# A change to a kernel

A Trainium2 kernel in raw Bass. Each change is traced through the code before it is run; then its result is given, and at the end why.

## The inputs

From the reference program:

~~~python
D_MODEL = 1024
BATCH = 1
SEQ = 256
DEPTH = 1
HEAD_DIM = 64
A_GROUPS = 4
A_WIDTH = A_GROUPS * HEAD_DIM
CHUNK = 128
B_HEADS = 6
B_WIDTH = B_HEADS * HEAD_DIM
DIL_PAIRS = ((128, 1), (512, 4), (2048, 16))
C_HEADS_PER_GROUP = 2
C_GROUPS = len(DIL_PAIRS)
C_HEADS = C_GROUPS * C_HEADS_PER_GROUP
C_WIDTH = C_HEADS * HEAD_DIM
C_DILATIONS = tuple(d for (w, d) in DIL_PAIRS for _ in range(C_HEADS_PER_GROUP))
N_OFFSETS = DIL_PAIRS[0][0] // DIL_PAIRS[0][1] + 1
MIX_WIDTH = A_WIDTH + B_WIDTH + C_WIDTH
IN_WIDTH = 2 * A_WIDTH + 3 * B_WIDTH + 3 * C_WIDTH
Q_BLOCK = 128
D_FF = 2816
CONV_WIDTH = 3
ROPE_THETA = 10000.0
EPS = 1e-6
N_MOD = 6
DEPTH_2 = 2
GRID_W = 64
N_HEADS = 16
N_KV_HEADS = 4
HEAD_DIM_2 = D_MODEL // N_HEADS
GROUP = N_HEADS // N_KV_HEADS
ATTN_QKV = N_HEADS * HEAD_DIM_2 + 2 * N_KV_HEADS * HEAD_DIM_2
GLA_HEADS = 4
GLA_DK = D_MODEL // 2 // GLA_HEADS
GLA_DV = D_MODEL // GLA_HEADS
GLA_QK = GLA_HEADS * GLA_DK
GLA_V = GLA_HEADS * GLA_DV
def setup_inputs(seed=0):
    out = dict(first_inputs(seed))
    for name, value in second_inputs(seed + 1).items():
        if name != "x":
            out[name + "_2"] = value
    return out
def setup_inputs(seed=0):
    import zlib
    import numpy as np
    out = dict(_drawn_inputs(seed))
    spreads = {}
    factors = {'g_sgu': 3.627,
     'conv_b': 2.971,
     'attn_q_norm_2': 8.0,
     'attn_k_norm_2': 6.744,
     'gla_b_gate_2': 3.091,
     'gla_out_norm_2': 3.114}
    for name, (base, spread) in spreads.items():
        noise = np.random.default_rng([zlib.crc32(name.encode()), seed]).standard_normal(out[name].shape)
        drawn = base * np.exp(spread * noise) if base else spread * noise
        out[name] = __import__('jax').numpy.asarray(drawn.astype(out[name].dtype))
    for name, factor in factors.items():
        out[name] = (out[name] * factor).astype(out[name].dtype)
    return out
~~~

## The kernel

This version passes the check below. Parts that the changes do not touch are left out, as marked.

~~~python
from contextlib import ExitStack
import numpy as np
import concourse.bass as bass
from concourse import mybir
ALU = mybir.AluOpType
ACT = mybir.ActivationFunctionType
AX = mybir.AxisListType
F32 = mybir.dt.float32
F32R = mybir.dt.float32r
P = 128
D = 1024
S = 256
KT = D // P
# ... lines 14 to 20 left out
CHUNK = KT * S
RAW_SLOTS = 4
# ... lines 23 to 25 left out
IN_BANKS = range(3)
MAGIC = 12582912.0
TWO_PI = (6.28125, 0.0019350051879882812, 3.0199159819e-07)
PI_BELOW = 3.1415925
# ... lines 30 to 35 stand in the diff
GLA = [12, 0, 1, 2, 3, 4, 5, 6, 7, 8, 9, 10, 11]
CONST_W = {
    "ident": P, "ones": P, "inv_freq": 1, "eps": 1, "one": 1, "ada_pick": 2, "ada_all": 1, "rope_swap": P, "tail": P, "tail_all": P, "before": P, "window": 3 * SP3, "upto": P,
    "axial_cos": S, "axial_sin": S, "head_mean": P,
# ... lines 40 to 87 left out
    out["after"], out["twice"] = np.tile(k > q, (1, TT)), np.tile(1.0 + (k == q), (1, TT))
# ... lines 89 to 97 left out
def weight_stream():
    ada = [("ada", p, q) for p in range(2, 6) for q in range(4)]
# ... lines 100 to 118 left out
STREAM = weight_stream()
LOAD_OF = {key: n for n, key in enumerate(STREAM)}
SPLITS = [key for key in STREAM if key[0] != "ada"]
SPLIT_OF = {key: n for n, key in enumerate(SPLITS)}
def schedule():
    ada = [("ada", p, q) for p in range(2, 6) for q in range(4)]
    s = [("setup",), ("ada", 1, 0), ("ada", 1, 1), ("turn_x",), ("rows", 1), ("ada", 1, 2), ("root", 0), ("ada", 1, 3),
         ("quarters", 0), ("mod", 1), ("gains", 0), ("total", 0), ("shift", 0), ("normed", 0), ("round", 0),
         ("shift", 1), ("round_low", 0), ("mod", 0, 0), ("first", 0), ("shift", 2), ("in_part", 0), ("shift", 3), ("in_part", 1),
         ("mod", 0, 1), ("first", 1), ("in_part", 2), ("in_part", 3)]
    extra = {0: [("angles",)], 1: [("rope", 0), ("rope", 1)], 2: [("rope", 2), ("rope", 3)], 3: [("rope", 4), ("rope", 5), ("w_sp",)],
             4: [("win_a", 0), ("win_a", 1), ("rows", 2), ("rows", 3), ("rows", 4)],
             5: [("win_a", 2)],
             6: [("win_a", 3), ("stick_a", 0), ("stick_a", 1)],
             7: [("win_a", 4), ("win_a", 5), ("v_norm",), ("stick_b", 0), ("stick_b", 1)],
             8: [("gate_mix",), ("stick_a", 2), ("stick_a", 3)],
# ... lines 135 to 148 stand in the diff
        s += [("ff_up", i)] if i < FF_STEPS else []
        s += [("mod", 5), ("gains", 3)] if i == 1 else []
        s += [("down", "down", i - 1)] if i > 0 else []
    s += [("add_down", "down"), ("unscaled", 3)] + [("squares", 2, n) for n in range(4)]
    s += [("qkv", 0), ("quarters", 2), ("qkv", 1, 0), ("sums",), ("qkv", 1, 1), ("k_a", 0), ("k_a", 1),
# ... lines 154 to 159 left out
          ("qkv", 5, 1), ("q_a", 7), ("att_o", 2), ("att_b", 3), ("q_turn", 6), ("att_scale", 4), ("split", 4, 0), ("split", 4, 1), ("att_y", 2), ("reserve", 4), ("att_a", 5), ("att_exps", 5), ("q_b", 3), ("q_turn", 7),
# ... lines 161 to 202 left out
def build(nc, a, out, known):
    marks, banks, counts, sems = {}, {}, {}, {}
    ctx = ExitStack()
    with ctx:
# ... lines 207 to 212 left out
        def mark(name, *event, by=1):
            counts[name] = counts.get(name, 0) + by
            assert (name, *event) not in marks, (name, event)
            marks[(name, *event)] = (name, counts[name])
            return sem(name), by
# ... lines 218 to 220 left out
        def at(*event):
            name, value = (event[0], 1) if known is None else known[0][event]
            return sem(name), value
        raw = sb("raw", [P, RAW_SLOTS, CHUNK])
# ... lines 225 to 229 left out
        mod = sb("mod", [P, 48])
        gain = sb("gain", [P, 4, KT])
        c_rep = sb("c_rep", [P, KT, 32])
        ada = sb("ada", [P, 2, D])
# ... lines 234 to 253 left out
        def cst(name):
            o, w = CONST_AT[name]
            return const[:, o:o + w]
        def col(name, i=0, n=1):
            return cols[:, COL_AT[name] + i:COL_AT[name] + i + n]
# ... lines 259 to 266 left out
        def take(pe, *job):
            if job[0] == "in":
                b = IN_BANKS[ring["chunks"] % len(IN_BANKS)]
                ring["chunks"] += 1
            else:
                b = ring["set"][ring["n"] % len(ring["set"])]
                ring["n"] += 1
            if b in ring["last"]:
                pe.wait_ge(*evacuated(*ring["last"][b]))
            ring["last"][b] = job
            banks[job] = b
            return psum[b]
        def bank(*job):
            return psum[0 if known is None else known[1][job]]
# ... lines 281 to 321 left out
        def wview(buf, slot, kt):
            return buf[:, slot, :].rearrange("p (k c) -> p k c", k=kt)
# ... lines 324 to 331 left out
        def landed(n):
            return at(f"raw_landed{n % RAW_SLOTS}", n)
        block = ctx.enter_context(nc.Block())
        @block.sync
        def _(sp):
# ... lines 337 to 394 left out
            def load_const(part):
                o, n = CONST_PARTS[part]
                sp.dma_start(const[:, o:o + n], a["const"][:, o:o + n]).then_inc(*mark(f"{part}_landed", 0, by=16))
            def load_rest():
                sp.dma_start(pos_i[:, :], a["positions"].broadcast_to([P, S])).then_inc(*mark("pos_landed", 0, by=16))
                load_const("rope_const")
            def load_mixers():
                load_const("more_const")
                sp.dma_start(w_sp_r, a["w_sp"][0].rearrange("g t s -> t g s")).then_inc(*mark("w_sp_landed", 0, by=16))
            def load_b_sp():
                for g in range(4):
                    sp.dma_start(b_sp_b[64 * (g % 2):64 * (g % 2) + 64, g // 2, :],
                                 a["b_sp"][0, g:g + 1, :].broadcast_to([64, P])).then_inc(*mark("b_sp_landed", g, by=16))
            between = {LOAD_OF[("ada", 1, 3)]: lambda: load_rows(1), LOAD_OF[("in", 1)] + 1: load_rest, LOAD_OF[("in", 2)] + 1: load_mixers,
                       LOAD_OF[("in", 3)]: lambda: load_rows(2), LOAD_OF[("in", 3)] + 1: lambda: load_rows(3),
                       LOAD_OF[("in", 4)]: lambda: load_rows(4), LOAD_OF[("in", 5)]: load_b_sp,
                       LOAD_OF[("gate", 4)]: lambda: load_const("late_const")}
            load_rows(0)
            load_const("const")
            for n, key in enumerate(STREAM):
                if n in between:
                    between[n]()
                if n >= RAW_SLOTS:
                    old = STREAM[n - RAW_SLOTS]
                    if old[0] == "ada":
                        sp.wait_ge(*at("ada_added", *old[1:]))
                    else:
                        sp.wait_ge(*at("w_lo", SPLIT_OF[old]))
                slot = n % RAW_SLOTS
                if key[0] == "wo":
                    t, c0 = key[1] // 2, 512 * (key[1] % 2)
                    w = a["attn_w_o_2"][0][:, c0:c0 + 512].rearrange("(t e j p) c -> t e p j c", t=2, e=2, j=4)
                    for e in range(2):
                        event = (n,) if e else (n, "part", e)
                        sp.dma_start(wview(raw, slot, 4)[HD * e:HD * e + HD, :, :], w[t, e])\
# ... lines 430 to 432 left out
                for j, (c0, src) in enumerate(parts):
                    dst = wview(raw, slot, kt)[:, :, c0:c0 + src.shape[2]]
                    event = (n,) if j == len(parts) - 1 else (n, "part", j)
                    sp.dma_start(dst, src).then_inc(*mark(f"raw_landed{slot}", *event, by=16))
            for t in range(TT):
                sp.wait_ge(*at("y_right", t))
                sp.dma_start(out[0, t * P:(t + 1) * P, 512:D], y_rows[:, t, 512:D])\
                    .then_inc(*mark("out_landed", t, by=16))
            sp.wait_ge(*at("out_landed", TT - 1))
            sp.wait_ge(*at("out_left_landed", TT - 1))
        @block.scalar
        def _(act):
            done = {"hi": 0}
            def weights_upto(n):
                while done["hi"] <= min(n, len(SPLITS) - 1):
                    m = done["hi"]
                    r = LOAD_OF[SPLITS[m]]
                    act.wait_ge(*landed(r))
                    if m >= SPLIT_SLOTS:
                        act.wait_ge(*at("chunk_used", m - SPLIT_SLOTS))
                    act.activation(chunk(w_hi, m % SPLIT_SLOTS, SPLITS[m]), chunk_raw(r % RAW_SLOTS, SPLITS[m]),
                                   ACT.Copy).then_inc(*mark("w_hi", m))
# ... lines 455 to 457 left out
            def high(idx, k, src, func=ACT.Copy, **kw):
# ... lines 459 to 469 left out
                act.activation(tiles(idx, k)[0], src, func, **kw).then_inc(*mark("high", idx, k))
            def split(idx, k):
# ... lines 472 to 481 left out
            def quarters(i):
                act.wait_ge(*at("job", "quarter", i))
                n = 2 if i == 2 else 1
                act.activation(work[:, 0:n, :].rearrange("p n s -> p (n s)"), bank("quarter", i)[:, 0:n * S], ACT.Copy)\
                    .then_inc(*mark("act_read", "quarter", i))
# ... lines 487 to 498 left out
            def total(i):
                act.wait_ge(*at("job", "sum", i))
                act.activation(rstd[:, :], bank("sum", i)[:, 0:S], ACT.Ln, scale=1.0 / (32 * D), bias=cst("eps"))\
                    .then_inc(*mark("act_read", "sum", i))
                act.wait_ge(*at("act_read", "sum", i))
                act.activation(rstd[:, :], rstd[:, :], ACT.Exp, scale=-0.5).then_inc(*mark("rstd", i))
            def copy(job, dst, func=ACT.Copy, **kw):
                act.wait_ge(*at("job", *job))
                act.activation(dst, bank(*job)[:, 0:S], func, **kw).then_inc(*mark("act_read", *job))
            def setup():
                act.dma_start(x_rows, a["x"][0].rearrange("(t p) c -> p t c", p=P)).then_inc(*mark("x_landed", 0, by=16))
                act.wait_ge(*at("cols", 0))
                act.activation(c_rep[:, :, :], col("c", 0, KT).rearrange("p (k o) -> p k o", o=1).broadcast_to([P, KT, 32]),
# ... lines 512 to 518 stand in the diff
                    act.activation(ada[:, p % 2, 0:512], bank("ada", p)[:, :], ACT.Copy).then_inc(*mark("act_read", "ada", p))
            def shift(c):
                if c % 2 == 1:
                    act.wait_ge(*at("ada_added", 0, c))
# ... lines 523 to 528 stand in the diff
                    act.activation(x_t[:, 2 * j:2 * j + 2, :], bank("x", j)[:, :].rearrange("p (k s) -> p k s", k=2),
                                   ACT.Copy).then_inc(*mark("act_read", "x", j))
                    for k in (2 * j, 2 * j + 1):
                        same(("x_new", 0, k), ("act_read", "x", j))
            def angles():
# ... lines 534 to 536 left out
            def root(i):
# ... lines 538 to 542 left out
            def round_first(n):
                weights_upto(n)
            def first(c):
                act.wait_ge(*at("dve_read", "mod", 0, c))
                for k in range(4 * c, 4 * c + 4):
                    act.wait_ge(*at("normed", 0, k))
                    high(0, k, y_t[:, k, :], ACT.Identity, bias=mod[:, k:k + 1])
            def scaled(i):
                for k in range(KT):
                    act.wait_ge(*at("normed", i, k))
# ... lines 553 to 584 left out
            def stick_a(h):
# ... lines 586 to 590 left out
                act.activation(stick(h), stick(h), ACT.Ln, bias=cst("one")).then_inc(*mark("stick_act", h, 2))
            def stick_b(h):
                act.wait_ge(*at("stick_tail", h))
                act.activation(stick(h), bank("stick", h)[:, 0:SP3], ACT.Exp).then_inc(*mark("act_read", "stick", h))
# ... lines 595 to 605 left out
            def win_c(h):
                act.wait_ge(*at("job", "win_t", h))
                act.activation(win_pt(h), bank("win_t", h)[:, 0:SP3], ACT.Copy).then_inc(*mark("act_read", "win_t", h))
            def project(kind, n):
                ahead((kind, n))
            def ff_up(i):
                if i == 1:
                    act.wait_ge(*at("ada_added", 5, 3))
# ... lines 614 to 650 left out
            def q_a(t):
# ... lines 652 to 660 left out
                act.activation(q_sq[:, t % 2, :], bank(*job)[:, 0:S], ACT.Square).then_inc(*mark("act_read", *job))
# ... lines 662 to 664 left out
            def k_b(t):
                act.wait_ge(*at("job", "k_mean", t))
                act.activation(k_rms[:, t, :], bank("k_mean", t)[:, 0:S], ACT.Ln, bias=cst("eps"))\
                    .then_inc(*mark("act_read", "k_mean", t))
                act.wait_ge(*at("act_read", "k_mean", t))
# ... lines 670 to 680 left out
            def att_exps(t):
# ... lines 682 to 684 left out
                for n in range(2):
                    for q in range(TT):
                        j = TT * n + q
                        act.activation(att_p[:, 2 * (t % 2) + n, q, :], bank("att", t, n)[:, q * S:(q + 1) * S], ACT.Exp,
                                       scale=q_mean[:, q, 2 * t + n:2 * t + n + 1], bias=pair_small(t, 1)[:, j:j + 1],
                                       accum_out=pair_small(t, 2)[:, j:j + 1])\
                            .then_inc(*(mark("act_read", "att", t, n) if q else mark("att_exp", t, n)))
            def att_b(t):
                for n in range(2):
# ... lines 694 to 696 left out
                    act.activation(att_pt[:, 2 * (t % 2) + n, :, :],
                                   bank("att_t", t, n)[:, :].rearrange("p (k s) -> p k s", k=TT), ACT.Copy)\
                        .then_inc(*mark("act_read", "att_t", t, n))
# ... lines 700 to 703 left out
            def mlp_up(layer, i, m=0):
# ... lines 705 to 723 left out
            def gla(n, m=0):
# ... lines 725 to 731 left out
            def silu(j):
                act.wait_ge(*at("dve_read", "gla", 9 + j // 2, j % 2))
                act.activation(gr[:, j, :], gr[:, j, :], ACT.Silu).then_inc(*mark("gla_gate", j))
            def gate(h):
# ... lines 736 to 738 left out
                for n in range(2):
                    act.activation(work[:, n, :], bank("logit", h)[:, n * S:(n + 1) * S], ACT.Abs,
                                   bias=col("b_gate", 4 * n + h)).then_inc(*mark("gate_abs", h, n))
# ... lines 742 to 744 left out
                act.activation(work[:, 0:2, :], work[:, 0:2, :], ACT.Ln, bias=cst("one")).then_inc(*mark("gate_ln", h))
# ... lines 746 to 751 left out
            def mix(h):
# ... lines 753 to 755 left out
                act.activation(pair[:, h % 2, :, :], bank("pair_fwd", h)[:, :].rearrange("p (t s) -> p t s", t=TT),
                               ACT.Copy).then_inc(*mark("act_read", "pair_fwd", h))
# ... lines 758 to 764 left out
            def head_root(h):
# ... lines 766 to 768 left out
                act.activation(work[:, h, :], bank("gla_sum", h)[:, 0:S], ACT.Ln, scale=1.0 / S, bias=cst("eps"))\
                    .then_inc(*mark("act_read", "gla_sum", h))
                act.wait_ge(*at("act_read", "gla_sum", h))
# ... lines 772 to 774 left out
            def finish():
                act.wait_ge(*at("w_lo", len(SPLITS) - 1))
                for t in range(TT):
# ... lines 778 to 789 left out
                        .then_inc(*mark("last_rstd", t))
                    act.wait_ge(*at("last_rstd", t))
                    act.wait_ge(*at("weighted", t, 0))
                    act.activation(y_rows[:, t, 0:512], weighted[:, t, 0:512], ACT.Identity, scale=small[:, 72 + t:73 + t])\
                        .then_inc(*mark("y_left", t))
# ... lines 795 to 801 stand in the diff
                     "project": project, "heads_out": heads_out, "ff_up": ff_up, "down": down, "qkv": qkv, "q_a": q_a,
                     "sums": sums, "k_a": k_a, "k_b": k_b, "values": values, "q_scale": q_scale, "att_exps": att_exps, "att_b": att_b,
                     "att_y": att_y, "mlp_up": mlp_up, "mlp_act": mlp_act, "gla": gla, "gla_in": gla_in, "gate": gate, "mix": mix,
                     "mixed": mixed, "down_rows": down_rows, "head_root": head_root, "finish": finish}
            for step in schedule():
                if step[0] in steps:
                    steps[step[0]](*step[1:])
        @block.vector
        def _(dve):
            done = {"lo": 0}
            def weights_lo_upto(n):
                while done["lo"] <= min(n, len(SPLITS) - 1):
# ... lines 814 to 816 left out
                    dve.wait_ge(*landed(r))
# ... lines 818 to 835 left out
            def gla(n, m=0):
                if m == 0:
                    ahead(("gla", n))
            def mlp_up(layer, i, m=0):
                if m == 0:
                    ahead(("mlp_in", layer, i))
            def split(idx, k):
# ... lines 843 to 854 left out
            def sums():
# ... lines 856 to 859 left out
                dve.tensor_tensor(spare[:, 1, :], spare[:, 0, :], rstd[:, :], ALU.add).then_inc(*mark("log_both", 0))
# ... lines 861 to 883 left out
            def setup():
                columns(0)
            def angles():
# ... lines 887 to 896 left out
                dve.tensor_scalar(angle[:, 5, :], angle[:, 5, :], -MAGIC, None, ALU.add).then_inc(*mark("reduce", 3))
# ... lines 898 to 910 left out
            def mask_w_sp():
                dve.wait_ge(*at("more_const_landed", 0))
                for g in range(4):
                    dve.wait_ge(*at("job", "w_sp", 0))
                    dve.tensor_tensor(w_sp_t[:, g, :], bank("w_sp", 0)[:, g * P:(g + 1) * P], cst("upto"), ALU.mult)\
                        .then_inc(*(mark("dve_read", "w_sp", 0) if g == 3 else mark("w_sp_masked", g)))
            def modulation(p, q=None):
                if q is not None:
                    dve.wait_ge(*at("job", "mod", 0, q))
                    dve.tensor_tensor(mod[:, 4 * q:4 * q + 4], bank("mod", 0, q)[:, 0:4], col("b_ada", 4 * q, 4), ALU.add)\
                        .then_inc(*mark("dve_read", "mod", 0, q))
                    return
                dve.wait_ge(*at("job", "mod", p))
                sums = mod[:, KT * p:KT * p + KT].rearrange("p (h b) -> p b h", h=2)
                bias = col("b_ada", KT * p, KT).rearrange("p (h b) -> p b h", h=2)
                if p == 1:
                    dve.wait_ge(*at("cols", 1))
# ... lines 928 to 937 stand in the diff
                    dve.scalar_tensor_tensor(out=gain[:, 0, :], in0=mod[:, 8:16], scalar=1.0, in1=col("g_mix", 0, KT),
                                             op0=ALU.add, op1=ALU.mult).then_inc(*mark("gains", 0))
                elif n == 1:
                    dve.wait_ge(*at("dve_read", "mod", 2))
                    dve.tensor_scalar(gain[:, 2, :], mod[:, 16:24], 1.0, None, ALU.add).then_inc(*mark("gains", 1))
                elif n == 2:
                    dve.wait_ge(*at("dve_read", "mod", 4))
                    dve.scalar_tensor_tensor(out=gain[:, 1, :], in0=mod[:, 32:40], scalar=1.0,
                                             in1=col("g_ffn", 0, KT), op0=ALU.add, op1=ALU.mult)\
                        .then_inc(*mark("gains", 2))
                else:
                    dve.wait_ge(*at("dve_read", "mod", 5))
                    dve.tensor_scalar(gain[:, 3, :], mod[:, 40:48], 1.0, None, ALU.add).then_inc(*mark("gains", 3))
                    dve.wait_ge(*at("gains", 3))
            def normed(i, k):
                dve.scalar_tensor_tensor(out=y_t[:, k, :], in0=x_t[:, k, :], scalar=gain[:, i, k:k + 1],
                                         in1=rstd[:, :], op0=ALU.mult, op1=ALU.mult).then_inc(*mark("normed", i, k))
            def all_normed(i):
                dve.wait_ge(*at("rstd", i))
                dve.wait_ge(*at("gains", 2 * i))
                for k in range(KT):
                    normed(i, k)
            def round_low(n):
# ... lines 961 to 966 left out
            def first(c):
                for k in range(4 * c, 4 * c + 4):
                    low_of_scaled(0, k)
            def scaled(i):
                dve.wait_ge(*at("rstd", i))
                dve.wait_ge(*at("gains", 2 * i))
# ... lines 973 to 977 left out
            def rope(t):
                dve.wait_ge(*at("job", "rope", t))
# ... lines 980 to 986 left out
                dve.tensor_tensor(work[:, 1, :], bank("rope", t)[:, 0:S], angle[:, 0, :], ALU.mult)\
                    .then_inc(*mark("dve_read", "rope", t))
                dve.wait_ge(*at("dve_read", "rope", t))
                dst = cq_t[:, t, :] if t < 3 else ck_t[:, t - 3, :]
                dve.tensor_tensor(dst, work[:, 0, :], work[:, 1, :], ALU.add).then_inc(*mark("roped", t, 2))
            def v_norm():
                dve.wait_ge(*at("act_read", "in", IN_V, 1))
# ... lines 994 to 1003 left out
            def gate_mix():
                dve.wait_ge(*at("b_sp_landed", 3))
                for m in range(2):
                    dve.wait_ge(*at("job", "gated", m))
                    if m == 0:
                        dve.wait_ge(*at("low", 0, KT - 1))
                        dve.wait_ge(*at("act_read", "in", IN_U, 1))
                    dve.scalar_tensor_tensor(out=blocks3(work[:, 4 + m, :]), in0=blocks3(bank("gated", m)[:, 0:S]),
                                             scalar=col("g_sgu", m),
                                             in1=b_sp_b[:, m:m + 1, :].broadcast_to([P, TT, P]),
                                             op0=ALU.mult, op1=ALU.add).then_inc(*mark("dve_read", "gated", m))
# ... lines 1015 to 1021 left out
            def stick_a(h):
                dve.wait_ge(*at("stick_act", h, 2))
                dve.scalar_tensor_tensor(out=stick(h), in0=bank("stick", h)[:, 0:SP3], scalar=0.0, in1=stick(h),
                                         op0=ALU.max, op1=ALU.add).then_inc(*mark("stick_soft", h))
                dve.wait_ge(*at("stick_soft", h))
                dve.tensor_tensor(diag(stick(h)), diag(stick(h)), before(), ALU.mult).then_inc(*mark("stick_masked", h))
            def stick_b(h):
                dve.wait_ge(*at("act_read", "stick", h))
                dve.scalar_tensor_tensor(out=diag(stick(h)), in0=diag(stick(h)), scalar=1.0, in1=before(),
                                         op0=ALU.min, op1=ALU.mult).then_inc(*mark("stick_weight", h))
            def stick_c(m):
# ... lines 1033 to 1073 left out
            def win_d(m):
# ... lines 1075 to 1077 left out
            def project(kind, n):
                i = NEXT_NORM[kind]
                ahead((kind, n), 2 if n >= 2 else 1)
                for m in range(2):
                    k = 2 * n + m
                    dve.wait_ge(*at("job", kind, n, m))
                    if kind == "out":
                        if k == 0:
                            dve.wait_ge(*at("gains", 1))
# ... lines 1087 to 1124 left out
            def mlp_act(layer, i):
                if (layer, i) == (0, 1):
                    dve.memset(ada[:, 0, :], 0.0).then_inc(*mark("w_gate_zero", 0))
# ... lines 1128 to 1164 left out
            def turn(dst, src, *event):
# ... lines 1166 to 1171 left out
                dve.stream_shuffle(swapped, src, AXIAL_PAIRS).then_inc(*mark("turn_swapped", *event))
                dve.tensor_tensor(own, src, both("axial_cos"), ALU.mult).then_inc(*mark("turn_cos", *event))
# ... lines 1174 to 1177 left out
                dve.tensor_tensor(dst, own, swapped, ALU.add).then_inc(*mark(*event))
# ... lines 1179 to 1205 left out
            def att_a(t):
                if t >= 2:
                    dve.wait_ge(*at("act_read", "att", t - 2, 1))
# ... lines 1209 to 1219 left out
            def att_scale(t):
                dve.wait_ge(*at("act_read", "att", t, 1))
# ... lines 1222 to 1255 left out
            def gate(h):
# ... lines 1257 to 1270 left out
                dve.tensor_tensor_scan(work[:, 5, ::-1], cst("scan_bwd")[:, ::-1], work[:, 3, ::-1], 0.0,
                                       ALU.mult, ALU.add).then_inc(*mark("gate_sum", h, 1))
# ... lines 1273 to 1279 left out
            def keys(h):
                dve.wait_ge(*at("decay", h, 1))
                dve.wait_ge(*at("dve_read", "gla", 4, 1))
# ... lines 1283 to 1299 left out
            def mix(h):
                dst = pair[:, h % 2, :, :].rearrange("p t s -> p (t s)").rearrange("p (n c) -> p n c", c=P)[:, 0:4:3, :]
                dve.wait_ge(*at("act_read", "pair_fwd", h))
# ... lines 1303 to 1306 left out
                dve.tensor_tensor(dst, dst, blocks3(cst("twice")), ALU.mult).then_inc(*mark("paired", h))
# ... lines 1308 to 1322 left out
            def finish():
                dve.wait_ge(*at("g_last_landed", 0))
                for t in range(TT):
                    for half in range(2):
                        r = slice(512 * half, 512 * half + 512)
                        dve.wait_ge(*at("last_square", t, half))
                        if half == 0:
                            dve.tensor_scalar(small[:, 68 + t:69 + t], small[:, 64 + t:65 + t], 1.0 / D, EPS, ALU.mult, ALU.add)\
                                .then_inc(*mark("last_bias", t))
                        dve.tensor_tensor(weighted[:, t, r], sum_rows(t, half)[:, :], g_last[:, r], ALU.mult)\
                            .then_inc(*mark("weighted", t, half))
                    dve.wait_ge(*at("weighted", t, 1))
                    dve.wait_ge(*at("last_rstd", t))
# ... lines 1336 to 1342 stand in the diff
                     "project": project, "ff_up": ff_up, "mlp_act": mlp_act, "add_down": add_down, "q_b": q_b, "q_turn": q_turn,
                     "k_a": k_a, "k_b": k_b, "k_c": k_c, "att_a": att_a, "att_scale": att_scale,
                     "att_y": att_y, "gla_in": gla_in, "gate": gate, "keys": keys, "mix": mix,
                     "mixed": mixed, "head_norm": head_norm, "head_gate": head_gate, "down_rows": down_rows, "finish": finish}
            for step in schedule():
                if step[0] in steps:
                    steps[step[0]](*step[1:])
        @block.tensor
        def _(pe):
            seen = set()
            first_sums = []
            def operand(idx, k):
                if (idx, k) not in seen:
                    seen.add((idx, k))
# ... lines 1357 to 1420 left out
            def setup():
                pe.wait_ge(*at("const_landed", 0))
                turn_rows(0)
            def turn_x():
                pe.wait_ge(*at("x_landed", 0))
                for j in range(4):
                    dst = take(pe, "x", j)
                    for kk in range(2):
                        for t in range(TT):
                            k = 2 * j + kk
                            ins = pe.transpose(dst[:, kk * S + t * P:kk * S + t * P + P],
                                               x_rows[:, t, k * P:k * P + P], cst("ident"))
                    ins.then_inc(*mark("job", "x", j))
            def turn_w_sp():
                pe.wait_ge(*at("w_sp_landed", 0))
                dst = take(pe, "w_sp", 0)
                for g in range(4):
# ... lines 1438 to 1443 stand in the diff
                    if ADA_BANK in ring["last"]:
                        pe.wait_ge(*evacuated(*ring["last"][ADA_BANK]))
                    ring["last"][ADA_BANK] = ("ada", p)
                    banks[("ada", p)] = ADA_BANK
                    pe.wait_ge(*at("c_act", 0))
                pe.wait_ge(*landed(r))
                src = wview(raw, r % RAW_SLOTS, 2)
                for kk in range(2):
                    for half in range(2):
                        g = 32 * (2 * kk + half)
                        ins = pe.matmul(dst[g:g + 32, :], c_rep[:, 2 * q + kk, :], src[:, kk, 512 * half:512 * half + 512],
                                        start=(q == 0), stop=(q == 3), skip_group_check=True)
                ins.then_inc(*mark("ada_added", p, q))
            def shift(c):
                r, half = LOAD_OF[("ada", 0, c)], c // 2
                dst = psum[ADA_BANK]
                if c % 2 == 0:
                    pe.wait_ge(*(at("act_read", "ada", 1) if c == 0 else at("act_read", "ada", 0, 0)))
                    ring["last"][ADA_BANK] = ("ada", 0, half)
                    banks[("ada", 0, half)] = ADA_BANK
                pe.wait_ge(*landed(r))
                src = wview(raw, r % RAW_SLOTS, 4)
                for k in range(4):
                    ins = pe.matmul(dst[32 * k:32 * k + 32, :], c_rep[:, 4 * (c % 2) + k, :], src[:, k, :], start=(c % 2 == 0),
                                    stop=(c % 2 == 1), skip_group_check=True)
                ins.then_inc(*mark("ada_added", 0, c))
            def modulation(p, q=None):
                if q is not None:
                    pe.wait_ge(*at("act_read", "ada", 0, q))
                    dst = take(pe, "mod", 0, q)
                    for b in range(4):
                        ins = pe.matmul(dst[:, b:b + 1], ada[:, 0, 512 * q + b * P:512 * q + (b + 1) * P], cst("ada_all"),
# ... lines 1476 to 1490 stand in the diff
                def low_part(m, tiles):
                    for k in tiles:
                        ins = crossed(first_sums[m], wview(w_lo, slot, KT)[:, k, m * P:m * P + P], h_hi[:, k, :], k == KT - 1)
                    return ins
                if c == 0:
                    first_sums.extend(take(pe, *key, m)[:, 0:S] for m in range(2))
# ... lines 1497 to 1513 left out
            def rope(t):
                if t == 0:
                    pe.wait_ge(*at("rope_const_landed", 0))
                pe.wait_ge(*at("act_read", "in", t // 2, t % 2))
                pe.matmul(take(pe, "rope", t)[:, 0:S], cst("rope_swap"), cqk[:, t, :], start=True, stop=True)\
                    .then_inc(*mark("job", "rope", t))
# ... lines 1520 to 1530 left out
            def stick_a(h):
                if h % 2:
                    return
                pe.wait_ge(*at("act_read", "in", 5, 1))
# ... lines 1535 to 1560 left out
            def stick_c(m):
                dst = take(pe, "stick_o", m)
                pe.wait_ge(*at("stick_weight", 2 * m + 1))
                pe.wait_ge(*at("act_read", "in", 10, 1))
# ... lines 1565 to 1579 left out
            def win_c(h):
# ... lines 1581 to 1585 left out
            def win_d(m):
                dst = take(pe, "win_o", m)
                pe.wait_ge(*at("act_read", "win_t", 2 * m + 1))
                values_out(dst, m, 6 * HD, (win_pt(2 * m), win_pt(2 * m + 1))).then_inc(*mark("job", "win_o", m))
            def project(kind, n):
# ... lines 1591 to 1617 left out
            def mlp_up(layer, i, m=None):
# ... lines 1619 to 1714 left out
            def heads_out(q, half):
# ... lines 1716 to 1719 left out
                def high_part(o):
                    b = 4 + o // 2
                    first = q < 2 and half == 0 and o % 2 == 0
# ... lines 1723 to 1779 left out
            def sums():
                pe.wait_ge(*at("act_read", "quarter", 2))
                dst = take(pe, "sum", 2)
                for n in range(2):
                    ins = pe.matmul(dst[:, n * S:(n + 1) * S], cst("ones"), work[:, n, :], start=True, stop=True,
                                    skip_group_check=True)
                ins.then_inc(*mark("job", "sum", 2))
            def total(i):
                if i not in (4, 6):
                    factor(i)
            def factor(i):
                pe.wait_ge(*at("act_read", "quarter", i))
# ... lines 1792 to 1794 left out
            def r_cols(i):
                pe.wait_ge(*(at("rstd_both", 3) if i == 3 else at("rstd", i)))
                dst, src = take(pe, "r_cols", i), (rstd_x if i == 3 else rstd)
# ... lines 1798 to 1801 left out
            def q_b(c):
                dst = take(pe, "q_mean", c)
                for e in range(2):
                    t = 2 * c + e
                    pe.wait_ge(*at("act_read", "qkv", 2 + t // 2, t % 2))
# ... lines 1807 to 1833 left out
            def att_o(t):
                pe.wait_ge(*at("act_read", "att_t", t, 1))
                pe.wait_ge(*at("act_read", "qkv", V_CHUNK, 1))
                dst = take(pe, "att_o", t)
                for n in range(2):
                    g = 2 * (t // 4) + n
                    for k in range(TT):
                        ins = pe.matmul(dst[HD * n:HD * n + HD, 0:S], v2[:, k, g * HD:g * HD + HD],
                                        att_pt[:, 2 * (t % 2) + n, k, :], start=(k == 0), stop=(k == TT - 1),
                                        skip_group_check=True)
                ins.then_inc(*mark("job", "att_o", t))
            def gla(n, m=None):
# ... lines 1846 to 1848 left out
                    feature_tile(6, ("gla", n), m)
# ... lines 1850 to 1852 left out
                    project_chunk(6, ("gla", n), token_tile if 5 <= n < 9 else feature_tile)
            def logits(pair_of):
                if pair_of == 0:
                    pe.wait_ge(*at("w_gate_landed", 3, 1))
                    pe.wait_ge(*at("dve_read", "gla", 0, 0))
# ... lines 1858 to 1878 left out
            def mixed(h):
                pe.wait_ge(*at("paired", h))
                pe.wait_ge(*at("act_read", "gla", 8, 1))
                for m in range(2):
                    dst = take(pe, "gla_o", h, m)
# ... lines 1884 to 1887 left out
            def head_sum(h):
                dst = take(pe, "gla_sum", h)[:, 0:S]
                for m in range(2):
                    pe.wait_ge(*at("gla_square", h, m))
# ... lines 1892 to 1898 stand in the diff
                     "mlp_up": mlp_up, "down": down, "reserve": reserve, "heads_out": heads_out, "add_down": add_down,
                     "qkv": qkv, "q_b": q_b, "k_b": k_b,
                     "sums": sums, "quarters": quarters, "total": total, "r_cols": r_cols, "att_a": att_a, "att_b": att_b, "att_o": att_o,
                     "gla": gla, "logits": logits, "mix": mix, "mixed": mixed, "head_sum": head_sum,
                     "down_rows": down_rows, "x_rows": x_into_sums}
            for step in schedule():
                if step[0] in steps:
                    steps[step[0]](*step[1:])
    return marks, banks
_INS = ['x', 'c', 'positions', 'w_ada', 'b_ada', 'g_mix', 'w_in', 'g_sgu', 'w_sp', 'b_sp', 'w_out', 'g_ffn', 'w_up',
# ... lines 1909 to 1925 left out
~~~

## The check

Each version is built for the chip and then run in the instruction-level simulator with its race detector on. The run must end, and the outputs must be finite and agree with the reference within bounds. A version can fail by a data race, a semaphore race, a deadlock, NaN or inf, wrong values, a read of memory that it has not written, or a refusal by the build. The simulator fills memory that was never written with NaN and refuses most reads of bytes that still belong to an earlier tile.

## Change 1, to the kernel above

~~~diff
--- before.py
+++ after.py
@@ -30,6 +30,7 @@
 IN_COLS = [1664, 1920, 2176, 512, 768, 1024, 0, 256, 1280, (1536, 2432), 2560]
 IN_U, IN_V = 6, 7
 ADA_BESIDE = [0, 1, 1, 2, 1, 1, 1, 1, 2, 1, 1]
+ON_DVE = (3, 4)
 K_CHUNK, V_CHUNK = 0, 1
 EARLY = 2
 AXIAL_PAIRS = [(lane + 16) % 32 for lane in range(32)]
@@ -135,14 +136,14 @@
              9: [("stick_a", 4), ("stick_b", 2), ("win_b",), ("stick_b", 3), ("stick_a", 5)],
              10: [("stick_b", 4), ("stick_b", 5), ("win_c", 0), ("win_c", 1), ("split", 1, 0), ("split", 1, 1),
                   ("stick_c", 0), ("win_c", 2), ("win_c", 3), ("win_d", 0), ("stick_c", 1), ("split", 1, 2),
-                  ("win_c", 4), ("win_c", 5), ("win_d", 1), ("split", 1, 3), ("stick_c", 2), ("mod", 3),
+                  ("win_c", 4), ("win_c", 5), ("fold", 3), ("win_d", 1), ("split", 1, 3), ("stick_c", 2), ("mod", 3),
                   ("win_d", 2), ("split", 1, 4), ("split", 1, 5), ("split", 1, 6), ("split", 1, 7)]}
     extra[5].append(("mod", 2))
     for n in range(11):
         s.append(("in", n))
         s += [ada.pop(0) for _ in range(ADA_BESIDE[n])]
         s += extra.get(n, [])
-    s += [("gains", 1), ("project", "out", 0), ("project", "out", 1), ("project", "out", 2), ("mod", 4),
+    s += [("gains", 1), ("project", "out", 0), ("fold", 4), ("project", "out", 1), ("project", "out", 2), ("mod", 4),
           ("project", "out", 3), ("gains", 2), ("ada", 5, 0), ("root", 1), ("quarters", 1), ("ada", 5, 1), ("total", 1), ("ada", 5, 2),
           ("scaled", 1), ("ada", 5, 3)]
     for i in range(FF_STEPS + 1):
@@ -512,7 +513,7 @@
                                ACT.Silu).then_inc(*mark("c_act", 0))
                 act.preload_act_table_set("natural_log_exp_and_others")
             def ada_sums(p, q):
-                if q == 3:
+                if q == 3 and p not in ON_DVE:
                     act.wait_ge(*at("ada_added", p, 3))
                     if p > 1:
                         act.wait_ge(*(at("job", "mod", 0, 1) if p == 2 else at("job", "mod", p - 2)))
@@ -523,6 +524,9 @@
                     o = 512 * (c // 2)
                     act.activation(ada[:, 0, o:o + 512], bank("ada", 0, c // 2)[:, :], ACT.Copy)\
                         .then_inc(*mark("act_read", "ada", 0, c // 2))
+            def fold(p):
+                act.wait_ge(*at("job", "fold", p))
+                act.activation(ada[:, p % 2, 0:S], bank("fold", p)[:, 0:S], ACT.Copy).then_inc(*mark("act_read", "fold", p))
             def turn_x():
                 for j in range(4):
                     act.wait_ge(*at("job", "x", j))
@@ -795,7 +799,7 @@
                     act.wait_ge(*at("y_left", t))
                     act.dma_start(out[0, t * P:(t + 1) * P, 0:512], y_rows[:, t, 0:512])\
                         .then_inc(*mark("out_left_landed", t, by=16))
-            steps = {"setup": setup, "ada": ada_sums, "turn_x": turn_x, "angles": angles, "root": root, "round": round_first, "shift": shift, "first": first, "scaled": scaled,
+            steps = {"setup": setup, "ada": ada_sums, "fold": fold, "turn_x": turn_x, "angles": angles, "root": root, "round": round_first, "shift": shift, "first": first, "scaled": scaled,
                      "split": split, "silu": silu, "unscaled": unscaled,
                      "squares": squares, "quarters": quarters, "total": total, "in": take_in, "v_norm": v_norm,
                      "stick_a": stick_a, "stick_b": stick_b, "win_a": win_a, "win_b": win_b, "win_c": win_c,
@@ -928,10 +932,33 @@
                     dve.tensor_tensor(sums, bank("mod", p)[:, 0:KT].rearrange("p (b h) -> p b h", h=2), bias, ALU.add)\
                         .then_inc(*mark("dve_read", "mod", p))
                     return
+                if p in ON_DVE:
+                    folded = bank("mod", p)[:, 0:S:32].rearrange("p (b g) -> p g b", g=4)
+                    dve.tensor_tensor(mod[:, KT * p:KT * p + KT].rearrange("p (g b) -> p g b", b=2), folded,
+                                      col("b_ada", KT * p, KT).rearrange("p (g b) -> p g b", b=2), ALU.add)\
+                        .then_inc(*mark("dve_read", "mod", p))
+                    return
                 groups = bank("mod", p)[:, 0:512:32].rearrange("p (b k h) -> p b h k", k=2, h=2)
                 dve.tensor_reduce(sums, groups, AX.X, ALU.add).then_inc(*mark("mod_summed", p))
                 dve.wait_ge(*at("mod_summed", p))
                 dve.tensor_tensor(sums, sums, bias, ALU.add).then_inc(*mark("dve_read", "mod", p))
+            def ada_step(p, q):
+                if p not in ON_DVE:
+                    return
+                r, total = LOAD_OF[("ada", p, q)], ada[:, p % 2, :]
+                dve.wait_ge(*landed(r))
+                if q == 0:
+                    dve.wait_ge(*at("c_act", 0))
+                    dve.wait_ge(*at("job", "mod", p - 2))
+                for kk in range(2):
+                    k, src = 2 * q + kk, wview(raw, r % RAW_SLOTS, 2)[:, kk, :]
+                    if k == 0:
+                        ins = dve.tensor_scalar(total, src, c_rep[:, 0, 0:1], None, ALU.mult)
+                    else:
+                        dve.wait_ge(*(at("ada_added", p, q - 1) if kk == 0 else at("ada_half", p, q)))
+                        ins = dve.scalar_tensor_tensor(out=total, in0=src, scalar=c_rep[:, k, 0:1], in1=total,
+                                                       op0=ALU.mult, op1=ALU.add)
+                    ins.then_inc(*(mark("ada_added", p, q) if kk else mark("ada_half", p, q)))
             def gains(n):
                 if n == 0:
                     dve.wait_ge(*at("dve_read", "mod", 1))
@@ -1336,7 +1363,7 @@
                     dve.tensor_scalar(y_rows[:, t, 512:D], weighted[:, t, 512:D], small[:, 72 + t:73 + t], None, ALU.mult)\
                         .then_inc(*mark("y_right", t))
             steps = {"setup": setup, "rows": columns, "angles": angles, "w_sp": mask_w_sp, "in": take_in, "down": down, "qkv": qkv,
-                     "gla": gla, "mlp_up": mlp_up, "mod": modulation, "gains": gains, "normed": all_normed, "round_low": round_low, "first": first, "scaled": scaled, "rope": rope,
+                     "gla": gla, "mlp_up": mlp_up, "mod": modulation, "ada": ada_step, "gains": gains, "normed": all_normed, "round_low": round_low, "first": first, "scaled": scaled, "rope": rope,
                      "v_norm": v_norm, "gate_mix": gate_mix, "stick_a": stick_a, "stick_b": stick_b,
                      "stick_c": stick_c, "win_a": win_a, "win_b": win_b, "win_d": win_d, "split": split,
                      "unscaled": unscaled, "sums": sums, "r_cols": r_cols, "rescale": rescale, "heads_out": heads_out,
@@ -1438,6 +1465,8 @@
                     ins = pe.transpose(dst[:, g * P:(g + 1) * P], w_sp_r[:, g, :], cst("ident"))
                 ins.then_inc(*mark("job", "w_sp", 0))
             def ada_step(p, q):
+                if p in ON_DVE:
+                    return
                 r = LOAD_OF[("ada", p, q)]
                 dst = psum[ADA_BANK]
                 if q == 0:
@@ -1476,15 +1505,22 @@
                                         start=True, stop=True)
                     ins.then_inc(*mark("job", "mod", 0, q))
                     return
-                pe.wait_ge(*at("act_read", "ada", p))
+                pe.wait_ge(*(at("act_read", "fold", p) if p in ON_DVE else at("act_read", "ada", p)))
                 dst = take(pe, "mod", p)
-                for b in range(4):
+                for b in range(2 if p in ON_DVE else 4):
                     sums = ada[:, p % 2, b * P:(b + 1) * P]
                     if p == 1:
                         ins = pe.matmul(dst[:, 2 * b:2 * b + 2], sums, cst("ada_pick"), start=True, stop=True)
                     else:
                         ins = pe.transpose(dst[:, b * P:(b + 1) * P], sums, cst("ident"))
                 ins.then_inc(*mark("job", "mod", p))
+            def fold(p):
+                pe.wait_ge(*at("ada_added", p, 3))
+                dst = take(pe, "fold", p)
+                for g in range(4):
+                    ins = pe.matmul(dst[32 * g:32 * g + 32, 0:S], cst("ones")[:, 0:32], ada[:, p % 2, g * S:g * S + S],
+                                    start=True, stop=True, skip_group_check=True)
+                ins.then_inc(*mark("job", "fold", p))
             def in_part(c):
                 key = ("in", 0)
                 slot = weights(key)
@@ -1892,7 +1928,7 @@
                     ins = pe.matmul(dst, cst("ones"), gla_sq[:, 2 * (h % 2) + m, :], start=(m == 0), stop=(m == 1))
                 ins.then_inc(*mark("job", "gla_sum", h))
             steps = {"setup": setup, "rows": turn_rows, "turn_x": turn_x, "w_sp": turn_w_sp, "ada": ada_step, "shift": shift, "in_part": in_part,
-                     "mod": modulation,
+                     "mod": modulation, "fold": fold,
                      "in": take_in, "rope": rope,
                      "gate_mix": gate_mix, "stick_a": stick_a, "stick_b": stick_b, "stick_c": stick_c,
                      "win_a": win_a, "win_c": win_c, "win_d": win_d, "project": project, "ff_up": ff_up,
~~~

### Trace

1. The diff, hunk by hunk.
   - `ON_DVE = (3, 4)`: modulation parts 3 and 4 change engine.
   - Schedule: `("fold", 3)` goes before `("win_d", 1)`, and `("fold", 4)` after `("project", "out", 0)`.
   - Scalar `ada_sums` skips parts 3 and 4. A new `fold` copies a PSUM bank to `ada[:, p % 2, 0:S]`, and the `steps` map gains it.
   - Vector `modulation` reads 8 columns for parts 3 and 4. The new `ada_step` writes `ada[:, p % 2, :]` and marks `ada_half` and `ada_added`. The map gains `"ada"`.
   - Tensor `ada_step` returns early for parts 3 and 4. `modulation` does 2 transposes for them. A new `fold` does four matmuls into a ring bank. The map gains it.

2. Arithmetic of the new path. `wview(raw, slot, 2)` is [128, 2, 1024], since CHUNK = 8*256 = 2048. For q=0, kk=0, k=0 writes `total`; kk=1 adds k=1. In the middle, q=2 gives k=4 and 5. The last, q=3, gives k=6 and 7. All eight k are covered, with the same pairing `c_rep[:, 2*q+kk]` with `src[:, kk]` that the tensor version had. The scalar operand `c_rep[:, k, 0:1]` is [P, 1]. All these operands are in SBUF, which is legal for the vector engine.

3. Fold indices. Matmul g puts the column sums of `ada[:, p % 2, 256g:256g+256]` on partitions 32g..32g+31, one quadrant each. The Trainium skill's PSUM page says that the zero region covers the bank in the quadrants written, so four `start=True` matmuls do not clear one another. The transposes for b=0,1 put column 256g+128b+c at row c, column 128b+32g. `0:S:32` gives 8 entries i=4b+g, regrouped to `p g b`; `mod` index 2g+b is column block 2g+b. The values line up.

4. Does the fold copy overwrite live sums? Scalar `fold` waits on `at("job", "fold", p)`, which is attached to the last fold matmul, and matmuls complete in program order. The tensor transposes then wait on `act_read fold`. That path is closed.

5. Can part 3 overwrite part 1's `ada[:, 1, :]`? `dve.wait_ge(*at("job", "mod", p - 2))` waits for the matmuls of part 1. For part 4 it waits for job mod 2, which the tensor queue issues after both `mod 0` jobs. The reads end before the write.

6. Pops from `ADA_BESIDE`: cumulative 0, 1, 2, 4, 5, 6, 7, 8, 10, 11, 12. Part 3 is popped at n=4..7 and part 4 at n=8..10. `fold 3` stands in `extra[10]` and `fold 4` after the loop, so both follow their own q=3 in the schedule.

7. Who increments `ada_added` now? The tensor `ada_step` and `shift` still end with `mark("ada_added", ...)` for parts 1, 0, 2 and 5. The vector `ada_step` adds `mark("ada_added", p, q) if kk` for parts 3 and 4. `mark` is printed whole: `counts[name] = counts.get(name, 0) + by`, `marks[(name, *event)] = (name, counts[name])`, `return sem(name), by`. The key is the name alone, with no engine in it, and `at` returns `sem(name), value`. Two engines therefore share one semaphore and one running count, and the values follow the order in which the code emits the marks.

8. Which values result? The vector block stands before the tensor block. `bank` and `at` fall back to a dummy when `known is None`, and scalar code reads banks that tensor code fills in, which fits bodies traced in text order. The vector body then takes (3,0)..(3,3) = 1..4 and (4,0)..(4,3) = 5..8. The tensor body begins at (1,0) = 9, so (1,1) = 10, (1,2) = 11, (1,3) = 12. The duplicate assertion does not fire, because the events differ.

9. Run it. The tensor engine does `("ada", 1, 0)` through `("ada", 1, 3)` and can raise the count to at most 4. Scalar `ada_sums(1, 3)` executes `act.wait_ge(*at("ada_added", p, 3))`, that is, at least 12. Tensor `("mod", 1)` then waits on `at("act_read", "ada", 1)`, which comes only after that scalar wait. The first `shift`, which would add more, stands after `("mod", 1)` in the schedule and on the same in-order queue.

10. Can the vector engine supply the missing eight? Its first `ada_step(3, 0)` executes `dve.wait_ge(*at("job", "mod", p - 2))`, that is, mod 1, before any mark of `ada_added`. Vector `("mod", 1)` itself waits on `("job", "mod", 1)` even earlier. That job is stuck behind the scalar wait. So the vector engine waits for the tensor engine, which waits for the scalar engine, which waits for a count that neither can raise: 4 against 12.

11. The sync queue agrees: a load that reuses the slot of an `ada` part 1 chunk waits `at("ada_added", 1, 0)` = 9. It can only stop too. The head of `STREAM` is left out, but the cycle of step 10 does not need it.

12. What if bodies were traced with tensor first? Tensor marks would be 1..16 and vector (3,0) = 17. Vector q=1 waits for 17 through `at("ada_added", p, q - 1)`. Before part 5 and the later vector steps, the count reaches at most 4+4+4 = 12 from the tensor engine plus 1 from the vector engine itself. Tensor part 5 lies behind `("mod", 3)` and `("mod", 4)`, which need the folds, so that order hangs as well.

13. Is a semaphore race met first? No vector increment is reached before the stall, so the run has only tensor increments on this semaphore. A static check that complains about two incrementing engines would report it otherwise; nothing printed shows one.

14. Remaining place: `evacuated("fold", p)` for the ring bank is in left-out lines, so it stays open and is not needed.

15. Weighing: the data path and buffer reuse hold, but `ada_added` is one count shared by two engines, with trace-order values. The scalar wait for 12 against a reachable 4 is certain on every schedule and comes very early. The mixed increments rank second. The forecast is a deadlock.

Verdict before the run: it deadlocks (chance of passing: 4 in 100).

### Result

The version deadlocked.

~~~text
DeadlockException: Deadlock detected!
simulate(): machine quiescent with 11 timeline(s) still parked — deadlock:
  Core 0: PE waits for ACT, ACT waits for PE.
  Core 0: PE is stuck at I-4296 (EventSemaphore, just before kernel.py:1513): act_read (Sem125) is 4 and must be >= 5. ACT I-457 (Activation, kernel.py:520) would add 1, but ACT is stuck at it; 111 more instructions would add to it.
  Core 0: ACT is stuck at I-457 (Activation, kernel.py:520): ada_added (Sem107) is 4 and must be >= 12. PE I-4309 (Matmult, kernel.py:1496) would add 1, but comes 11 instructions after I-4296, where PE is stuck; 19 more instructions would add to it.
  Core 0: DVE is stuck at I-2036 (EventSemaphore, just before kernel.py:932): job (Sem124) is 7 and must be >= 8. PE I-4300 (Matmult, kernel.py:1513) would add 1, but comes 4 instructions after I-4296, where PE is stuck; 294 more instructions would add to it.
  Core 0: PL is stuck at I-12167 (EventSemaphore): barrier_Pool_Activation_PE_DVE_SP_gather
~~~

## Trying a fix

Steps 7 to 10 found it: ACT at kernel.py:520 sees `ada_added` at 4 of 12, the extra eight being DVE's; PE's `act_read` and DVE's `job` waits follow. The repair must separate engines' counts; DVE-only `ada_half` can carry both marks, including the sync reuse wait.

~~~diff
--- before.py
+++ after.py
@@ -419,5 +419,5 @@
                     old = STREAM[n - RAW_SLOTS]
                     if old[0] == "ada":
-                        sp.wait_ge(*at("ada_added", *old[1:]))
+                        sp.wait_ge(*(at("ada_half", *old[1:], 1) if old[1] in ON_DVE else at("ada_added", *old[1:])))
                     else:
                         sp.wait_ge(*at("w_lo", SPLIT_OF[old]))
@@ -956,8 +956,8 @@
                         ins = dve.tensor_scalar(total, src, c_rep[:, 0, 0:1], None, ALU.mult)
                     else:
-                        dve.wait_ge(*(at("ada_added", p, q - 1) if kk == 0 else at("ada_half", p, q)))
+                        dve.wait_ge(*(at("ada_half", p, q - 1, 1) if kk == 0 else at("ada_half", p, q, 0)))
                         ins = dve.scalar_tensor_tensor(out=total, in0=src, scalar=c_rep[:, k, 0:1], in1=total,
                                                        op0=ALU.mult, op1=ALU.add)
-                    ins.then_inc(*(mark("ada_added", p, q) if kk else mark("ada_half", p, q)))
+                    ins.then_inc(*mark("ada_half", p, q, kk))
             def gains(n):
                 if n == 0:
@@ -1516,5 +1516,5 @@
                 ins.then_inc(*mark("job", "mod", p))
             def fold(p):
-                pe.wait_ge(*at("ada_added", p, 3))
+                pe.wait_ge(*at("ada_half", p, 3, 1))
                 dst = take(pe, "fold", p)
                 for g in range(4):
~~~

`ada_added` returns to tensor increments alone, so part 1 ends at 4. `ada_half` rises 1 to 16 on the vector queue, and every printed consumer of parts 3 and 4 uses it; no semaphore is added. The main risk is a hidden cycle: the vector queue may wait for a later weight load while an `ada` chunk it must consume holds one of the four raw slots. The left-out stream order decides that. Chance of passing: 73 in 100.

The patched version passed the check.

The pass confirms that the split counts remove the stall, and that the raw-slot cycle the forecast feared through the left-out stream order does not stop this build. It does not settle the chip. The patch cures the fault: `mark("ada_half", p, q, kk)` numbers the vector engine's 16 marks, the three kinds of waiter follow them, and no engine, buffer or order of work is given up.

## Why change 1 failed

The deciding rule comes from the code: a wait asks for the number that its mark got in trace order, so that many increments, from whichever engine, must be able to run before it. Before the change one in-order tensor queue made all of the `ada_added` increments, in the order of their numbers. A chip, not run, would hang on the same unreachable count.

The trace in hindsight. The forecast was right. Steps 8 to 10 decided it, and they hold: the message lists the three engines as those steps stop them.

Step 8 rested on an inference that bodies are traced in text order; the printed "must be >= 12" bears it out. Step 11 leaned on the left-out head of `STREAM`, and the printed message lines give no wait for the sync queue. Step 14 left `evacuated("fold", p)` open; the patched version passes in the simulator with the `take` and the scalar copy of that fold unchanged.

The second-ranked concern, increments of one count by two engines, is absent from the patched version, where `ada_added` belongs to the tensor engine and `ada_half` to the vector engine.

To carry over. When work moves to another engine but keeps marking an old event name, check whether the semaphore's values are numbered per name in trace order, and compare the first wait's value with the increments that can run before it.
